# A change to a kernel

A Trainium2 kernel in raw Bass. Each change is traced through the code before it is run; then its result is given, and at the end why.

## The inputs

From the reference program:

~~~python
D_MODEL = 1024
BATCH = 1
SEQ = 128
DEPTH = 2
DEC_BATCH = 1
DEC_SEQ = 128
PAST_LEN = 128
GRID_W = 64
HD = 64
A_HEADS = 8
A_KV_HEADS = 2
A_GROUP = A_HEADS // A_KV_HEADS
WINDOW = 128
BLK = 128
B_HEADS = 4
B_HD = 64
C_HEADS = 8
C_NOPE = 64
C_ROPE = 32
C_V = 64
Q_LORA = 256
KV_LORA = 128
BRANCH_A = A_HEADS * HD
BRANCH_B = B_HEADS * 2 * B_HD
BRANCH_C = C_HEADS * C_V
IN_SPLITS = (A_HEADS * HD, A_KV_HEADS * HD, A_KV_HEADS * HD,
             B_HEADS * 2 * B_HD, B_HEADS * 2 * B_HD, B_HEADS * 2 * B_HD,
             Q_LORA, KV_LORA, C_ROPE, 3 * D_MODEL)
IN_COLS = sum(IN_SPLITS)
N_EXPERTS = 64
TOP_K = 6
N_GROUPS = 8
TOPK_GROUPS = 4
F_EXPERT = 256
F_SHARED = 256
ROUTED_SCALE = 2.5
QBLK = 128
ROPE_BASE = 10000.0
EPS = 1e-6
NEG = -1e30
kernel_name = "hybrid_diffusion_prefix_trunk_step"
~~~

The reference program's inputs, by name, type and shape:

~~~text
x_prompt: float32 [1, 128, 1024]
x_sample: float32 [1, 128, 1024]
cache_swa_k: float32 [1, 2, 128, 2, 64]
cache_swa_v: float32 [1, 2, 128, 2, 64]
cache_dif_k: float32 [1, 2, 128, 4, 2, 64]
cache_dif_v: float32 [1, 2, 128, 4, 128]
cache_mla_ckv: float32 [1, 2, 128, 128]
cache_mla_kpe: float32 [1, 2, 128, 32]
c: float32 [1, 1024]
c_ctx: float32 [1024]
w_mod: float32 [2, 1024, 6144]
b_mod: float32 [2, 6144]
norm_attn_pre: float32 [2, 1024]
norm_attn_post: float32 [2, 1024]
norm_ffn_pre: float32 [2, 1024]
norm_ffn_post: float32 [2, 1024]
w_in: float32 [2, 1024, 5792]
swa_sink: float32 [2, 8]
dif_lq1: float32 [2, 64]
dif_lk1: float32 [2, 64]
dif_lq2: float32 [2, 64]
dif_lk2: float32 [2, 64]
dif_subln: float32 [2, 128]
mla_q_norm: float32 [2, 256]
mla_w_uq: float32 [2, 256, 768]
mla_kv_norm: float32 [2, 128]
mla_w_ukv: float32 [2, 128, 1024]
w_branch_a: float32 [2, 512, 1024]
w_branch_b: float32 [2, 512, 1024]
w_branch_c: float32 [2, 512, 1024]
w_out: float32 [2, 1024, 1024]
router_w: float32 [2, 1024, 64]
router_bias: float32 [2, 64]
moe_w_gate: float32 [2, 64, 1024, 256]
moe_w_up: float32 [2, 64, 1024, 256]
moe_w_down: float32 [2, 64, 256, 1024]
shared_w_gate: float32 [2, 1024, 256]
shared_w_up: float32 [2, 1024, 256]
shared_w_down: float32 [2, 256, 1024]
~~~

## The kernel

This version passes the check below. Parts that the changes do not touch are left out, as marked.

~~~python
import math
from contextlib import ExitStack
import numpy as np
import concourse.bass as bass
from concourse import mybir
from concourse.bass import ds
F32 = mybir.dt.float32
I32 = mybir.dt.int32
U32 = mybir.dt.uint32
ALU = mybir.AluOpType
ACT = mybir.ActivationFunctionType
X = mybir.AxisListType.X
P = 128
D = 1024
KC = D // P
T = 256
DEPTH = 2
# ... lines 18 to 25 left out
N_EXPERTS, N_GROUPS, TOP_K, TOPK_GROUPS, F_EXPERT = 64, 8, 6, 4, 256
ROUTED_SCALE = 2.5
CAP = 64
ROUNDS_OF_8 = CAP // 8
HALF = D // 2
ROW = D + N_EXPERTS
PAIRS = N_EXPERTS // 2
XG = 3
# ... lines 34 to 38 left out
EXPERT_LOADS = 3 * N_EXPERTS
# ... lines 40 to 46 left out
SUMS = 8
ROOT_SCALE = -0.375
Z_JOBS, Z_QC, Z_KVC, Z_VD, Z_GL = 23, 7, 8, 9, 11
# ... lines 50 to 57 stand in the diff
    return job + 1 + (job >= 2) + (job >= Z_KVC)
def rope_tables(dim, rows, first):
    half = dim // 4
    inv = (np.float32(ROPE_BASE) ** (-np.arange(half, dtype=np.float32) / np.float32(half))).astype(np.float32)
    tok = np.arange(P)
    pos = np.stack([tok // GRID_W, tok % GRID_W]).astype(np.float32)
    cos, sin, swap = np.ones((P, P), np.float32), np.zeros((P, P), np.float32), np.zeros((P, P), np.float32)
    for r in range(first, rows):
        j = (r - first) % dim
        axis, i = j // (2 * half), j % (2 * half)
        angle = pos[axis] * inv[i % half]
        cos[r], sin[r] = np.cos(angle), np.sin(angle)
# ... lines 70 to 74 left out
CONSTS = ("ident", "ones", "cos_ab", "sin_ab", "swap_ab", "cos_c", "sin_c", "swap_c")
def constants():
    tables = [np.eye(P, dtype=np.float32), np.ones((P, P), np.float32)]
    tables += rope_tables(HD, P, 0)
# ... lines 79 to 84 stand in the diff
    with ExitStack() as ctx:
        def sb(name, shape, dt=F32):
            return ctx.enter_context(nc.sbuf_tensor(name, shape, dt))
        def sem(name):
            return ctx.enter_context(nc.semaphore(name))
# ... lines 90 to 99 stand in the diff
        parT = sb("parT", [P, PAR_ROWS])
        modT = sb("modT", [P, 48, 2])
        pre1 = sb("pre1", [P, KC, 2])
        pre2 = sb("pre2", [P, KC, 2])
        sums = sb("sums", [P, SUMS])
        roots = sb("roots", [P, SUMS, 3])
        sink = sb("sink", [P, A_HEADS])
        nsink = sb("nsink", [P, A_HEADS])
        rbias = sb("rbias", [P, N_EXPERTS])
        lamc = sb("lamc", [P, 2])
        lame = sb("lame", [P, 4])
        subl = sb("subl", [P, 1])
        condE = sb("condE", [P, KC, 2])
        negm = sb("negm", [P, 2, 4])
        psums = sb("psums", [P, 2, 4])
        sinke = sb("sinke", [P, 2, 4])
# ... lines 116 to 121 stand in the diff
        post_rows = nc.dram_tensor("post_rows", (2, 2, D), F32, kind="Internal").ap()
        table = nc.dram_tensor("h2_table", (T, ROW), F32, kind="Internal").ap()
        region = sb("region", [P, 23936])
        def view(at, *dims):
            n = math.prod(dims)
            v = region[:, at:at + n]
            if len(dims) == 2:
                return v.rearrange("p (a b) -> p a b", a=dims[0])
            if len(dims) == 3:
                return v.rearrange("p (a b c) -> p a b c", a=dims[0], b=dims[1])
            return v
# ... lines 133 to 167 left out
        rw = view(21760, KC, N_EXPERTS)
        postb = view(19456, 2, D)
        xn1 = view(8192, 2, D)
        xn2 = view(6144, 2, D)
        scaled = view(14336, 2, D)
        moe_scaled = view(6144, 2, D)
        h2x = view(3072, 2, ROW)
        xg = view(9216, XG, ROW)
        xe = view(12480, KC, P)
# ... lines 177 to 180 left out
        og = view(14528, D)
        hot = view(15552, T)
        keys = view(15808, T)[0:N_EXPERTS]
        lists = view(16064, CAP)[0:N_EXPERTS]
# ... lines 185 to 190 stand in the diff
        h2T = view(17408, KC, T)
        r_score, r_bias = view(2048, 2, N_EXPERTS), view(2176, 2, N_EXPERTS)
        r_top = view(2304, 2 * N_GROUPS, 8)
        r_gs, r_grep = view(2432, 2, 12), view(2456, 2, 12)
        r_g8, r_gm = view(2480, 2, 8), view(2496, 2, 8)
        r_mask, r_mrep = view(2512, 2, 66), view(2644, 2, 66)
# ... lines 197 to 200 left out
        ring_in = [sem(f"ring_in{i}") for i in range(RING_SLOTS)]
        ring_free = sem("ring_free")
        start_in, consts_in = sem("start_in"), sem("consts_in")
        params_in, weights_in, caches_in, lam_loaded, rw_in = (
            sem("params_in"), sem("weights_in"), sem("caches_in"), sem("lam_loaded"), sem("rw_in"))
        x_ready = sem("x_ready")
        start_tr, cond_exp, cond_ready = sem("start_tr"), sem("cond_exp"), sem("cond_ready")
        params_free, params_tr = sem("params_free"), sem("params_tr")
        mod_done, mod_staged, mod_tr, mod_read, mod_ready = (
            sem("mod_done"), sem("mod_staged"), sem("mod_tr"), sem("mod_read"), sem("mod_ready"))
        sq_ready, ssq_ready, ssq_read, lora_ready = (
            sem("sq_ready"), sem("ssq_ready"), sem("ssq_read"), sem("lora_ready"))
        x_in, post_in, post_sums, rows_out, postb_in = (
            sem("x_in"), sem("post_in"), sem("post_sums"), sem("rows_out"), sem("postb_in"))
        sum_done, xn_ready, xn_tr, h_act, h_dve = (
            sem("sum_done"), sem("xn_ready"), sem("xn_tr"), sem("h_act"), sem("h_dve"))
        z_done, z_ev = sem("z_done"), sem("z_ev")
        prep_done, prep_ev = sem("prep_done"), sem("prep_ev")
        sink_exp = sem("sink_exp")
        lam_dot, lam_exp = sem("lam_dot"), sem("lam_exp")
        scores_done, negm_ready, prob_exp, prob_ready, prob_tr, probT_ready, pv_done, o_ready = (
            sem("scores_done"), sem("negm_ready"), sem("prob_exp"), sem("prob_ready"), sem("prob_tr"),
            sem("probT_ready"), sem("pv_done"), sem("o_ready"))
        od_sum, od_scaled, od_tr, od_ready = sem("od_sum"), sem("od_scaled"), sem("od_tr"), sem("od_ready")
        branch_done, merged_ready = sem("branch_done"), sem("merged_ready")
        wout_done, x1_ready = sem("wout_done"), sem("x1_ready")
        parts_ready, logits_done = sem("parts_ready"), sem("logits_done")
        router_done, route_exp = sem("router_done"), sem("route_exp")
        htok_tr, htok_ready = sem("htok_tr"), sem("htok_ready")
        shid_tr, shid_ready = sem("shid_tr"), sem("shid_ready")
# ... lines 231 to 236 stand in the diff
            sem("xe_tr"), sem("xe_ready"), sem("gu_done"), sem("tanh_ready"), sem("hid_ready"), sem("hid_tr"),
            sem("hidT_ready"), sem("down_done"), sem("og_ready"), sem("hot_ready"))
        comb_done = [sem(f"comb_done{t}") for t in range(2)]
        vector_step = sem("vector_step")
        pass_step, expert_step, tail_step, start_step = (
            sem("pass_step"), sem("expert_step"), sem("tail_step"), sem("start_step"))
        state_out, taken = sem("state_out"), sem("taken")
        y_out = sem("y_out")
# ... lines 245 to 254 left out
        def apart(engine):
            engine.sem_inc(taken, 1)
# ... lines 257 to 288 left out
        def _(pool):
            crow = view(2048, D)
            pool.dma_start(const[:], a["consts"]).then_inc(consts_in, 16)
# ... lines 292 to 301 left out
            for l in range(DEPTH):
# ... lines 303 to 310 left out
                pool.dma_start(rbias[:], at_layer(a["router_bias"], l).broadcast_to([P, N_EXPERTS])).then_inc(params_in, 16)
# ... lines 312 to 337 left out
                apart(pool)
# ... lines 339 to 343 left out
                apart(pool)
                pool.dma_start(rw.rearrange("p k n -> p (k n)"), at_layer(a["w_router"], l).rearrange("o p n -> p (o n)")).then_inc(rw_in, 16)
                def load_post(which):
                    for t in range(2):
                        pool.dma_start(postb[:, t, :], post_rows[which, t:t + 1, :].broadcast_to([P, D])).then_inc(postb_in, 16)
                pool.wait_ge(rows_out, (l + 1) * MOD_BATCH * 16)
                apart(pool)
                load_post(0)
                pool.wait_ge(wout_done, l * 4 + 4)
                apart(pool)
                pool.memset(xg, 0.0).then_inc(xg_set, 1)
# ... lines 355 to 376 stand in the diff
                        pool.indirect_dma_start(xg[:, g % XG, :], None, table, bass.IndirectOffsetOnAxis(ap=row_i[:, g:g + 1], axis=0),
                                                bounds_check=T - 1, oob_is_err=False).then_inc(xg_in[g % XG], 16)
                pool.reg_add(passes, passes, npass)
            pool.wait_ge(state_out, DEPTH * 6 * 16)
            for t, name in enumerate(("y_prompt", "y_sample")):
                pool.wait_ge(x_ready, DEPTH * 2 + t + 1)
                apart(pool)
# ... lines 384 to 386 left out
        def _(pe):
            crow = view(2048, D)
            def transpose(out, in_, n=P):
                return pe.transpose(out, in_, ident[0:n, 0:n])
# ... lines 391 to 397 left out
            for l in range(DEPTH):
# ... lines 399 to 403 left out
                def normalised(call, t, src, bank, frees=0):
                    pe.wait_ge(xn_ready, l * 4 + (2 * call + t + 1))
                    for c in range(KC):
                        last = transpose(PS[:, bank + c // 4, (c % 4) * P:(c % 4 + 1) * P], src[:, t, c * P:(c + 1) * P])
                        if c == 0 and frees:
                            release(last, frees)
                        if c % 4 == 3:
                            last.then_inc(xn_tr, 1)
                def release(first, loads=1):
                    first.then_inc(ring_free, loads)
# ... lines 414 to 561 left out
                pe.matmul(PS[:, 7, 0:T], ones, sq_lora[:, 2, :], start=True, stop=True).then_inc(ssq_ready, 1)
# ... lines 563 to 718 left out
                def router(t):
                    if t:
                        pe.wait_ge(parts_ready, l * 2 + 1)
                    for k in range(KC):
                        tile_ready(t, k)
                        side = (k % 2) * N_EXPERTS
                        last = pe.matmul(PS[side:side + N_EXPERTS, 3, t * P:(t + 1) * P], rw[:, k, :], h2T[:, k, t * P:(t + 1) * P],
                                         start=(k < 2), stop=(k >= KC - 2), skip_group_check=True)
                    last.then_inc(router_done, 1)
                def logits(t):
                    pe.wait_ge(parts_ready, l * 2 + t + 1)
                    pe.matmul(PS[:, 1, t * N_EXPERTS:(t + 1) * N_EXPERTS], partials[:, t, :], stack, start=True, stop=True).then_inc(logits_done, 1)
                def token_rows(t, half):
# ... lines 732 to 746 stand in the diff
                        last = transpose(PS[:, 2 + t, f * P:(f + 1) * P], sh_rows[:, t, f * P:(f + 1) * P])
                    last.then_inc(shid_tr, 1)
                def shared_down(t):
# ... lines 750 to 752 left out
                    pe.wait_ge(htok_ready, l * 4 + 2 * t + 2)
                    for half in range(2):
                        for f in range(2):
                            last = pe.matmul(PS[:, 4 + 2 * t + half, :], shid[:, f, t * P:(t + 1) * P],
                                             down_slot(L_SH + 2)[:, f, half * HALF:(half + 1) * HALF],
                                             start=(f == 0), stop=(f == 1), skip_group_check=True)
                    return last
                normalised(1, 0, xn2, 0, frees=2)
                pe.wait_ge(rw_in, (l + 1) * 16)
# ... lines 762 to 782 stand in the diff
                pe.wait_ge(npass_ready, l + 1)
                apart(pe)
                npass = pe.value_load(npass_i[0:1, 0:1], min_val=1, max_val=4)
                with pe.Fori(0, npass) as p:
                    q = pe.snap(before_l + p)
                    base = pe.snap(rounds + ROUNDS + p * PASS_ROUNDS)
# ... lines 789 to 797 stand in the diff
                                    arrived(n, base)
                                w = ring[:, n % RING_SLOTS, :].rearrange("p (k c) -> p k c", k=4)
                                last = pe.matmul(PS[e * CAP:(e + 1) * CAP, 0, :], xe[:, k, e * CAP:(e + 1) * CAP], w[:, k % 4, :],
                                                 start=(k == 0), stop=(k == KC - 1), skip_group_check=True)
                                if e == 0 and (k == 4 or (k == 0 and g >= 1)):
                                    release(last, 2)
                        last.then_inc(gu_done, 1)
                    def transpose_hidden(g):
# ... lines 806 to 811 stand in the diff
                            arrived(6 * g + 4 + e, base)
                        pe.wait_ge(hidT_ready, pairs + (g + 1))
                        if g >= 1:
                            pe.wait_ge(og_ready, done + 2 * g)
                        for half in range(2):
                            for f in range(2):
                                for e in range(2):
                                    w = down_slot(6 * g + 4 + e)
                                    last = pe.matmul(PS[e * CAP:(e + 1) * CAP, 2 + half, :], hid[:, f, e * CAP:(e + 1) * CAP],
# ... lines 821 to 832 stand in the diff
                    def combine(g, t, frees=0):
                        if t == 0:
                            pe.wait_ge(hot_ready, pairs + (g + 1))
                        for half in range(2):
                            pe.wait_ge(og_ready, done + (2 * g + half + 1))
                            last = pe.matmul(PS[:, 4 + 2 * t + half, :], hot[:, t * P:(t + 1) * P], og[:, half * HALF:(half + 1) * HALF],
                                             start=False, stop=True, skip_group_check=True)
# ... lines 840 to 865 stand in the diff
                pe.reg_add(passes, passes, npass)
        @block.scalar
        def _(act):
            def bank(b):
                return PS[:, b, :]
# ... lines 871 to 876 left out
            for l in range(DEPTH):
# ... lines 878 to 897 left out
                def stage_mod(group):
                    act.wait_ge(mod_done, l * 3 + group + 1)
                    act.activation(mod_rows[:, group, :], bank((1, 5, 6)[group]), ACT.Copy).then_inc(mod_staged, 1)
# ... lines 901 to 903 left out
                for j in range(2):
                    act.activation(qA[:, 2 * j:2 * j + 2, :], halves(projected(j)), ACT.Copy).then_inc(z_ev, 1)
                b = projected(2)
                act.activation(kA[:, 0:T], b[:, 0:T], ACT.Copy).then_inc(z_ev, 1)
                act.activation(vA[:, 0:2, :], halves(b[:, T:2 * T]), ACT.Copy).then_inc(z_ev, 1)
                for j in (3, 4):
                    if j == 4:
                        stage_mod(1)
                    act.activation(qB[:, 2 * j - 6:2 * j - 4, :], halves(projected(j)), ACT.Copy).then_inc(z_ev, 1)
                for j in (5, 6):
                    act.activation(kB[:, 2 * j - 10:2 * j - 8, 0:T], halves(projected(j)), ACT.Copy).then_inc(z_ev, 1)
                act.wait_ge(lam_dot, l + 1)
                act.activation(lame[:, 0:2], lame[:, 2:4], ACT.Exp).then_inc(lam_exp, 1)
                act.activation(qcT, halves(projected(Z_QC)), ACT.Copy).then_inc(z_ev, 1)
                b = projected(Z_KVC)
                act.activation(kvcT, b[:, 0:T], ACT.Copy).then_inc(z_ev, 1)
                act.activation(kC[0:C_QK, 0, 0:T], b[0:C_QK, T:2 * T], ACT.Copy).then_inc(z_ev, 1)
# ... lines 921 to 924 left out
                for j in range(2):
                    act.activation(vB[:, 0:2, j * T:(j + 1) * T], halves(projected(Z_VD + j)), ACT.Copy).then_inc(z_ev, 1)
# ... lines 927 to 948 left out
                def copy_probT(u):
# ... lines 950 to 953 left out
                    act.activation(probT[:, u % 2, 0:n * P], PS[:, 6, 0:n * P], ACT.Copy).then_inc(probT_ready, 1)
# ... lines 955 to 971 left out
                for i in range(2):
                    act.wait_ge(od_tr, l * 2 + i + 1)
                    act.activation(qB[:, 2 * i:2 * i + 2, :], halves(bank(4 + i)), ACT.Copy, scale=subl[:, 0:1]).then_inc(od_ready, 1)
# ... lines 975 to 978 left out
                def residual_sums(t):
                    act.wait_ge(x1_ready, l * 2 + t + 1)
                    sum_of_squares(3 + 2 * t, xr[:, t, :], xn2[:, t, :])
                def take_partials(t):
                    act.wait_ge(router_done, l * 2 + t + 1)
                    act.activation(partials[:, t, :], PS[:, 3, t * P:(t + 1) * P], ACT.Copy).then_inc(parts_ready, 1)
                def take_rows(t, half):
                    act.wait_ge(htok_tr, l * 4 + 2 * t + half + 1)
                    act.activation(h2x[:, t, half * HALF:(half + 1) * HALF], bank(4 + 2 * t + half), ACT.Copy).then_inc(htok_ready, 1)
                def shared_gate(t):
                    act.wait_ge(shared_gu, l * 2 + t + 1)
                    act.activation(sh_th[:, t, :], PS[:, 2 + t, 0:T], ACT.Tanh, scale=0.5).then_inc(shared_tanh, 1)
                def take_shared(t):
                    act.wait_ge(shid_tr, l * 2 + t + 1)
                    act.activation(shid[:, :, t * P:(t + 1) * P], PS[:, 2 + t, 0:2 * P].rearrange("p (f s) -> p f s", f=2), ACT.Copy).then_inc(shid_ready, 1)
                branch_sums(0)
                residual_sums(0)
# ... lines 996 to 1013 stand in the diff
                npass = act.value_load(npass_i[0:1, 0:1], min_val=1, max_val=4)
                with act.Fori(0, npass) as p:
                    q = act.snap(before_l + p)
                    done = act.snap(q * N_EXPERTS)
# ... lines 1018 to 1024 stand in the diff
                            act.wait_ge(hid_ready, done + 2 * g)
                        act.activation(th, PS[:, 0, 0:2 * P], ACT.Tanh, scale=0.5).then_inc(tanh_ready, 1)
                    def take_out(g, half):
                        act.wait_ge(down_done, done + (2 * g + half + 1))
# ... lines 1029 to 1035 stand in the diff
                                take_inputs(g + 1, half)
                        for half in range(2):
                            take_out(g, half)
                for t in range(2):
                    act.wait_ge(comb_done[t], (before_l + npass) * PAIRS)
# ... lines 1041 to 1043 left out
        def _(dve):
            ve = nc.vector
            class Chain:
                def __init__(self, semaphore, base):
                    self.semaphore, self.base, self.n = semaphore, base, 0
                def __call__(self, ins, own=False):
                    self.add(ins)
                    dve.wait_ge(self.semaphore, self.base + self.n)
                    if own:
                        apart(dve)
                def add(self, ins):
# ... lines 1055 to 1066 left out
            for l in range(DEPTH):
                before_l = dve.snap(passes, min_val=0, max_val=8)
                step = Chain(vector_step, l * VECTOR_STEPS)
                def per_column(v, shape, axis):
                    return v.unsqueeze(axis).broadcast_to(shape)
                def rstd(n, src, channels, scratch, eps=EPS):
                    var, y, t = scratch
                    dve.wait_ge(ssq_ready, l * NORMS + n + 1)
                    ve.tensor_scalar(var, src, 1.0 / channels, eps, ALU.mult, ALU.add).then_inc(ssq_read, 1)
# ... lines 1076 to 1099 left out
                def add_normalised(i, t, rows, rows_in, done, eps):
# ... lines 1101 to 1104 left out
                    ve.tensor_tensor(xr[:, t, :], xr[:, t, :], rows[:, t, :], ALU.add).then_inc(done, 1)
                def modulate(call, dst, t, b, scale, shift):
                    dve.wait_ge(xn_tr, l * 8 + (4 * call + 2 * t + 2))
                    for c in range(4, KC):
                        ve.tensor_scalar(dst[:, c, t * P:(t + 1) * P], PS[:, b + 1, (c - 4) * P:(c - 3) * P], scale[:, c, t:t + 1],
                                         shift[:, c, t:t + 1], ALU.mult, ALU.add).then_inc(h_dve, 1)
# ... lines 1111 to 1119 left out
                def mod_add(group, halves):
                    dve.wait_ge(mod_tr, l * 3 + group + 1)
                    src = PS[:, (1, 5, 6)[group], :].rearrange("p (a b g r) -> p a g b r", a=2, b=2, g=4)
                    for a_ in halves:
# ... lines 1124 to 1126 left out
                        ins = ve.tensor_tensor(dst, src[:, a_, :, :, 0:2], bias, ALU.add)
# ... lines 1128 to 1133 left out
                ve.scalar_tensor_tensor(out=pre1[:], in0=modT[:, 8:16, :], scalar=1.0, in1=gain(48), op0=ALU.add, op1=ALU.mult).then_inc(mod_ready, 1)
# ... lines 1135 to 1145 left out
                ve.tensor_copy(kC[C_NOPE:C_QK, :, T:T + P], per_column(b[C_NOPE:C_QK, 2 * P:3 * P], [C_ROPE, C_HEADS, P], 1)).then_inc(prep_ev, 1)
# ... lines 1147 to 1154 left out
                def rotate_heads(i, dst):
                    b = prep(i).rearrange("p (h s) -> p h s", h=4)
                    rotate(dst[:, :, P:T], b, per_column(cst["cos_ab"], [P, 4, P], 1), per_column(cst["sin_ab"], [P, 4, P], 1), rope4).then_inc(prep_ev, 1)
# ... lines 1158 to 1163 left out
                ve.scalar_tensor_tensor(out=pre2[:], in0=modT[:, 32:40, :], scalar=1.0, in1=gain(56), op0=ALU.add, op1=ALU.mult).then_inc(mod_ready, 1)
                dve.wait_ge(post_in, (l + 1) * 16)
                dve.wait_ge(mod_staged, l * 3 + 3)
                for i in range(2):
                    step(ve.tensor_tensor(post_sb[:, i, :], mod_rows[:, 1 + i, i * T:(i + 1) * T], post_pack[:, 2 * i, :], ALU.add))
                    ins = ve.scalar_tensor_tensor(out=post_sb[:, i, :], in0=post_sb[:, i, :], scalar=ROOT_SCALE, in1=post_pack[:, 2 * i + 1, :],
# ... lines 1170 to 1196 left out
                for i in range(2):
                    b = prep(11 + i)[qk].rearrange("p (h s) -> p h s", h=4)
                    rotate(qC[qk, 4 * i:4 * i + 4, P:T], b, per_column(cst["cos_c"][qk, :], [C_QK, 4, P], 1),
                           per_column(cst["sin_c"][qk, :], [C_QK, 4, P], 1), rope4[qk]).then_inc(prep_ev, 1)
# ... lines 1201 to 1228 left out
                def normalise(u):
# ... lines 1230 to 1240 left out
                    ins = ve.tensor_tensor(pr, pr, per_column(r, [P, n, kn], 2), ALU.mult)
                    if br == "B":
                        step(ins)
                        ins = ve.tensor_tensor(prob[:, u % 2, 0:T], prob[:, u % 2, 0:T], prob[:, u % 2, T:2 * T], ALU.add)
# ... lines 1245 to 1259 left out
                for s in range(UNITS + 3):
# ... lines 1261 to 1266 left out
                    if s == UNITS - 1:
# ... lines 1268 to 1270 left out
                        ve.tensor_tensor(od, od, per_column(r, [P, 2 * B_HEADS, P], 2), ALU.mult).then_inc(od_scaled, 1)
# ... lines 1272 to 1274 left out
                for j in range(KC):
# ... lines 1276 to 1281 left out
                    step(ve.tensor_tensor(m, m, merge_t[:, 0, :], ALU.add))
                    ve.tensor_tensor(m, m, merge_t[:, 1, :], ALU.add).then_inc(merged_ready, 1)
                    dve.wait_ge(merged_ready, l * KC + j + 1)
                for t in range(2):
                    add_normalised(2 + 2 * t, t, scaled, 1, x1_ready, 4 * EPS)
                    normalise_x(3 + 2 * t, t, xn2)
                def shared_hidden(t):
                    dve.wait_ge(shared_tanh, l * 2 + t + 1)
                    step(ve.scalar_tensor_tensor(out=sh_th[:, t, :], in0=sh_th[:, t, :], scalar=1.0, in1=PS[:, 2 + t, 0:T], op0=ALU.add, op1=ALU.mult))
                    ve.scalar_tensor_tensor(out=sh_rows[:, t, :], in0=PS[:, 2 + t, T:2 * T], scalar=0.5, in1=sh_th[:, t, :],
# ... lines 1292 to 1298 stand in the diff
                    step(ve.memset(v, -FAR))
                dve.wait_ge(route_exp, l + 1)
                step(ve.tensor_scalar(r_score, r_score, 0.5, 0.5, ALU.mult, ALU.add))
                step(ve.tensor_tensor(r_bias, r_score, per_column(rbias[:], both, 1), ALU.add), own=True)
                for t in range(2):
                    for g in range(N_GROUPS):
                        step.add(ve.max(r_top[:, t * N_GROUPS + g, :], r_bias[:, t, 8 * g:8 * g + 8]))
                dve.wait_ge(vector_step, step.base + step.n)
                tops = r_top.rearrange("p (t g) k -> p t g k", t=2)
                step(ve.tensor_tensor(r_gs[:, :, 0:8], tops[:, :, :, 0], tops[:, :, :, 1], ALU.add), own=True)
                for t in range(2):
                    step.add(ve.max(r_g8[:, t, :], r_gs[:, t, 0:8]))
                dve.wait_ge(vector_step, step.base + step.n)
                step(ve.memset(r_g8[:, :, TOPK_GROUPS:8], -FAR), own=True)
# ... lines 1313 to 1327 stand in the diff
                step(ve.memset(r_m8[:, :, TOP_K:8], -FAR), own=True)
                for t in range(2):
                    step.add(ve.match_replace(out=r_mrep[:, t, :], in_to_replace=r_m8[:, t, :], in_values=r_mask[:, t, :], imm_value=FAR))
                dve.wait_ge(vector_step, step.base + step.n)
                ve.tensor_scalar(sel[:], r_mrep[:, :, 0:N_EXPERTS], FAR / 2, None, ALU.is_ge).then_inc(sel_ready, 1)
                dve.wait_ge(sel_ready, l + 1)
                step(ve.tensor_tensor(gatew[:], r_score, sel[:], ALU.mult))
                step(ve.reduce_sum(r_sum, gatew[:], X))
# ... lines 1336 to 1343 stand in the diff
                    step(ve.scalar_tensor_tensor(out=r_np, in0=r_most, scalar=k * CAP + 0.5, in1=r_np, op0=ALU.is_gt, op1=ALU.add))
                ve.tensor_copy(npass_i[:], r_np).then_inc(npass_ready, 1)
                shared_hidden(1)
                dve.wait_ge(npass_ready, l + 1)
                apart(dve)
                npass = dve.value_load(npass_i[0:1, 0:1], min_val=1, max_val=4)
                dve.sem_inc(params_free, 1)
                assert step.n == VECTOR_STEPS, step.n
                with dve.Fori(0, npass) as p:
                    q = dve.snap(before_l + p)
# ... lines 1354 to 1359 stand in the diff
                            pstep(ve.max(eight, keys), own=True)
                        else:
# ... lines 1362 to 1371 stand in the diff
                        ve.scalar_tensor_tensor(out=act_g, in0=th, scalar=1.0, in1=PS[:, 0, 0:2 * P],
                                                op0=ALU.add, op1=ALU.mult).then_inc(expert_step, 1)
                        dve.wait_ge(expert_step, pairs + (g + 1))
                        for e in range(2):
                            rows = slice(e * CAP, (e + 1) * CAP)
                            ve.scalar_tensor_tensor(out=hid_rows[rows], in0=PS[rows, 0, 2 * P:4 * P],
                                                    scalar=xg[rows, g % XG, D + 2 * g + e:D + 2 * g + e + 1], in1=act_g[rows],
                                                    op0=ALU.mult, op1=ALU.mult).then_inc(hid_ready, 1)
                    def spread(g):
                        if g >= 1:
                            dve.wait_ge(comb_done[1], pairs + g)
                        ve.tensor_scalar(hot, tokkey, keyT[:, g:g + 1], None, ALU.is_equal).then_inc(hot_ready, 1)
# ... lines 1384 to 1386 left out
                    for g in range(PAIRS):
# ... lines 1388 to 1400 left out
def pack_blocks(w):
    out = np.zeros((DEPTH, LOADS, P, 2048), np.float32)
    for l in range(DEPTH):
# ... lines 1404 to 1421 left out
        for half in range(2):
            for b, name in enumerate(("w_branch_a", "w_branch_b", "w_branch_c")):
                put(L_BR + 3 * half + b, w[name][l][:, 512 * half:512 * half + 512])
        gate_up = np.concatenate([w["shared_w_gate"][l], w["shared_w_up"][l]], axis=1)
# ... lines 1426 to 1437 left out
def pack_experts(w):
    gate_up = np.concatenate([w["moe_w_gate"], w["moe_w_up"]], axis=3)
    gate_up = gate_up.reshape(DEPTH, N_EXPERTS, 2, 4, P, 2 * F_EXPERT).transpose(0, 1, 2, 4, 3, 5).reshape(DEPTH, N_EXPERTS, 2, P, 2048)
    down = rows_by_partition(w["moe_w_down"]).reshape(DEPTH, N_EXPERTS, 1, P, 2048)
    return np.ascontiguousarray(np.concatenate([gate_up, down], axis=2))
# ... lines 1443 to 1449 left out
def kernel(**inputs):
# ... lines 1451 to 1453 left out
    tables, lams = constants()
# ... lines 1455 to 1461 left out
    ins = {name: nc.dram_tensor(f"in_{name}", v.shape, mybir.dt.from_np(v.dtype), kind="ExternalInput").ap()
# ... lines 1463 to 1467 left out
~~~

## The check

Each version is built for the chip and then run in the instruction-level simulator with its race detector on. The run must end, and the outputs must be finite and agree with the reference within bounds. A version can fail by a data race, a semaphore race, a deadlock, NaN or inf, wrong values, a read of memory that it has not written, or a refusal by the build. The simulator fills memory that was never written with NaN and refuses most reads of bytes that still belong to an earlier tile.

## Change 1, to the kernel above

~~~diff
--- before.py
+++ after.py
@@ -50,8 +50,8 @@
 PREP_JOBS = 25
 NORMS = 2
 UNITS = 18
-VECTOR_STEPS = 248
-PASS_STEPS = 16
+VECTOR_STEPS = 246
+PASS_STEPS = 17
 TAIL_STEPS = 16
 ATT = [(br, t, g) for br in "ABC" for t, n in ((0, 2), (1, 4)) for g in range(n)]
 def projections_out(job):
@@ -79,6 +79,8 @@
     tables += rope_tables(C_ROPE, C_QK, C_NOPE)
     tables.append(np.tile(T - np.arange(T, dtype=np.float32), (P, 1)))
     tables.append(np.tile(np.eye(N_EXPERTS, dtype=np.float32), (2, 1)))
+    tables.append(np.triu(np.ones((P, P), np.float32), 1))
+    tables.append(np.repeat(T - np.arange(T, dtype=np.float32).reshape(2, P).T, 2, axis=1))
     lam = [[0.8 - 0.6 * math.exp(-0.3 * l), 1.0 - (0.8 - 0.6 * math.exp(-0.3 * l))] for l in range(DEPTH)]
     return np.concatenate(tables, axis=1), np.array(lam, np.float32)
 def hybrid_layers(nc, a, o):
@@ -90,10 +92,10 @@
         PS = ctx.enter_context(nc.psum_tensor("PS", [P, 8, 512], F32))
         ring = sb("ring", [P, RING_SLOTS, 2048])
         xr = sb("xr", [P, 2, D])
-        const = sb("const", [P, len(CONSTS) * P + T + N_EXPERTS])
+        const = sb("const", [P, len(CONSTS) * P + T + N_EXPERTS + P + 4])
         cst = {n: const[:, i * P:(i + 1) * P] for i, n in enumerate(CONSTS)}
         tokkey = const[:, len(CONSTS) * P:len(CONSTS) * P + T]
-        stack = const[:, len(CONSTS) * P + T:]
+        stack, ahead, tok_column = (const[:, len(CONSTS) * P + T:][:, i:i + n] for i, n in ((0, N_EXPERTS), (N_EXPERTS, P), (N_EXPERTS + P, 4)))
         ident, ones = cst["ident"], cst["ones"]
         condT = sb("condT", [P, KC, 32])
         prow = sb("prow", [PAR_ROWS, P])
@@ -116,6 +118,7 @@
         prec = sb("prec", [P, 2, 4])
         sel = sb("sel", [P, 2, N_EXPERTS])
         gatew = sb("gatew", [P, 2, N_EXPERTS])
+        ranks = sb("ranks", [P, 4])
         npass_i = sb("npass_i", [P, 1], I32)
         od_ssq = sb("od_ssq", [P, 2 * B_HEADS])
         od_norm = sb("od_norm", [P, 3, 2 * B_HEADS])
@@ -185,6 +188,7 @@
         keyT = view(16128, PAIRS)
         row_i = view(16160, PAIRS).bitcast(U32)
         shid = view(0, 2, T)
+        first_hot = view(1024, 2, P)
         sh_th = view(5248, 2, T)
         sh_rows = view(16384, 2, T)
         partials = view(16896, 2, P)
@@ -231,6 +235,8 @@
         shared_gu, shared_tanh, shared_hid = sem("shared_gu"), sem("shared_tanh"), sem("shared_hid")
         sel_ready, keys_tr, npass_ready = sem("sel_ready"), sem("keys_tr"), sem("npass_ready")
         xg_set, gw_ready, table_in = sem("xg_set"), sem("gw_ready"), sem("table_in")
+        ranks_done, first_hot_ready, first_done, first_rows = (
+            sem("ranks_done"), sem("first_hot_ready"), sem("first_done"), sem("first_rows"))
         list_ready, list_tr, rows_ready = sem("list_ready"), sem("list_tr"), sem("rows_ready")
         xg_in = [sem(f"xg_in{i}") for i in range(XG)]
         xe_tr, xe_ready, gu_done, tanh_ready, hid_ready, hid_tr, hidT_ready, down_done, og_ready, hot_ready = (
@@ -355,22 +361,28 @@
                 pool.wait_ge(x1_ready, (l + 1) * 2)
                 apart(pool)
                 load_post(1)
-                pool.wait_ge(htok_ready, l * 4 + 4)
+                for t in range(2):
+                    pool.wait_ge(htok_ready, l * 4 + 2 * t + 2)
+                    apart(pool)
+                    pool.dma_start(table[P * t:P * (t + 1), 0:D], h2x[:, t, 0:D]).then_inc(table_in, 16)
                 pool.wait_ge(gw_ready, l + 1)
                 apart(pool)
                 for t in range(2):
-                    pool.dma_start(table[P * t:P * (t + 1), :], h2x[:, t, :]).then_inc(table_in, 16)
+                    pool.dma_start(table[P * t:P * (t + 1), D:ROW], h2x[:, t, D:ROW]).then_inc(table_in, 16)
                 pool.wait_ge(npass_ready, l + 1)
                 apart(pool)
                 npass = pool.value_load(npass_i[0:1, 0:1], min_val=1, max_val=4)
-                pool.wait_ge(table_in, (l + 1) * 32)
+                pool.wait_ge(table_in, (l + 1) * 64)
                 pool.wait_ge(xg_set, l + 1)
                 apart(pool)
                 with pool.Fori(0, npass) as p:
                     q = pool.snap(pool.snap(passes, min_val=0, max_val=8) + p)
-                    pool.wait_ge(rows_ready, q + 1)
+                    pool.wait_ge(first_rows, q + 1)
                     apart(pool)
                     for g in range(PAIRS):
+                        if g == 1:
+                            pool.wait_ge(rows_ready, q + 1)
+                            apart(pool)
                         if g >= XG:
                             pool.wait_ge(hid_ready, q * N_EXPERTS + 2 * (g - XG + 1))
                             apart(pool)
@@ -732,15 +744,16 @@
                     for c in range(4):
                         last = transpose(PS[:, 4 + 2 * t + half, c * P:(c + 1) * P], h2T[:, 4 * half + c, t * P:(t + 1) * P])
                     last.then_inc(htok_tr, 1)
-                def shared_gate_up(t):
-                    for k in range(KC):
+                def shared_gate_up(t, steps=range(KC)):
+                    for k in steps:
                         if t == 0 and k % 4 == 0:
                             arrived(L_SH + k // 4)
                         last = pe.matmul(PS[:, 2 + t, :], h2T[:, k, t * P:(t + 1) * P], wide(L_SH + k // 4)[:, k % 4, :],
                                          start=(k == 0), stop=(k == KC - 1))
                         if t == 1 and k == 4:
                             release(last)
-                    last.then_inc(shared_gu, 1)
+                    if k == KC - 1:
+                        last.then_inc(shared_gu, 1)
                 def shared_transposes(t):
                     pe.wait_ge(shared_hid, l * 2 + t + 1)
                     for f in range(2):
@@ -762,21 +775,28 @@
                 router(0)
                 for half in range(2):
                     token_rows(0, half)
-                shared_gate_up(0)
+                shared_gate_up(0, range(3))
+                normalised(1, 1, xn2, 6)
+                shared_gate_up(0, range(3, 5))
                 logits(0)
-                normalised(1, 1, xn2, 6)
                 router(1)
-                token_rows(1, 0)
+                shared_gate_up(0, range(5, 6))
                 logits(1)
-                token_rows(1, 1)
-                shared_transposes(0)
+                shared_gate_up(0, range(6, KC))
+                for half in range(2):
+                    token_rows(1, half)
                 shared_gate_up(1)
                 pe.wait_ge(sel_ready, l + 1)
                 release(pe.matmul(PS[:, 0, 0:N_EXPERTS], ones, sel[:, 0, :], start=True, stop=False))
                 pe.matmul(PS[:, 0, 0:N_EXPERTS], ones, sel[:, 1, :], start=False, stop=True)
-                for t in range(2):
-                    last = transpose(PS[0:N_EXPERTS, 0, P + t * P:P + (t + 1) * P], sel[:, t, :])
+                r0 = N_EXPERTS
+                pe.matmul(PS[:, 0, r0:r0 + 2], ahead, sel[:, 0, 0:2], start=True, stop=True, skip_group_check=True)
+                pe.matmul(PS[:, 0, r0 + 2:r0 + 4], ahead, sel[:, 1, 0:2], start=True, stop=False, skip_group_check=True)
+                pe.matmul(PS[:, 0, r0 + 2:r0 + 4], ones, sel[:, 0, 0:2], start=False, stop=True, skip_group_check=True).then_inc(ranks_done, 1)
+                for t in range(2):
+                    last = transpose(PS[0:N_EXPERTS, 1, P + t * P:P + (t + 1) * P], sel[:, t, :])
                 last.then_inc(keys_tr, 1)
+                shared_transposes(0)
                 shared_down(0)
                 shared_transposes(1)
                 release(shared_down(1))
@@ -789,9 +809,18 @@
                     done = pe.snap(q * N_EXPERTS)
                     pairs = pe.snap(q * PAIRS)
                     pe_gathers = [pe.snap(q * (16 * len(range(i, PAIRS, XG)))) for i in range(XG)]
+                    def transpose_lists():
+                        pe.wait_ge(list_ready, q + 1)
+                        apart(pe)
+                        for e in range(2):
+                            last = pe.matmul(PS[e * CAP:(e + 1) * CAP, 2, 0:PAIRS], lists, ident[0:N_EXPERTS, e:N_EXPERTS:2],
+                                             start=True, stop=True)
+                        last.then_inc(list_tr, 1)
                     def gate_up(g):
                         pe.wait_ge(xe_ready, done + (2 * g + 2))
                         for k in range(KC):
+                            if g == 0 and k == 3:
+                                transpose_lists()
                             for e in range(2):
                                 n = 6 * g + 2 * (k // 4) + e
                                 if k % 4 == 0:
@@ -806,6 +835,8 @@
                         pe.wait_ge(hid_ready, done + (2 * g + 2))
                         for f in range(2):
                             last = transpose(PS[:, 0, f * P:(f + 1) * P], hid_rows[:, f * P:(f + 1) * P])
+                            if f == 0 and g == 0:
+                                release(last, 2)
                         last.then_inc(hid_tr, 1)
                     def down(g):
                         for e in range(2):
@@ -821,12 +852,13 @@
                                                      w[:, f, half * HALF:(half + 1) * HALF], start=(f == 0), stop=(f == 1), skip_group_check=True)
                             last.then_inc(down_done, 1)
                     def transpose_inputs(g, half, frees=0):
+                        bank = 3 if g == 0 and half else 1
                         if half == 0:
                             pe.wait_ge(xg_in[g % XG], pe_gathers[g % XG] + 16 * (g // XG + 1))
-                        if g >= 1 or half:
+                        if g >= 1:
                             pe.wait_ge(xe_ready, done + (2 * g + half))
                         for c in range(4):
-                            last = transpose(PS[:, 1, c * P:(c + 1) * P], xg[:, g % XG, (4 * half + c) * P:(4 * half + c + 1) * P])
+                            last = transpose(PS[:, bank, c * P:(c + 1) * P], xg[:, g % XG, (4 * half + c) * P:(4 * half + c + 1) * P])
                             if c == 0 and frees:
                                 release(last, frees)
                         last.then_inc(xe_tr, 1)
@@ -840,26 +872,27 @@
                             if half == 0 and frees:
                                 release(last, frees)
                         last.then_inc(comb_done[t], 1)
-                    pe.wait_ge(list_ready, q + 1)
-                    apart(pe)
-                    for e in range(2):
-                        last = pe.matmul(PS[e * CAP:(e + 1) * CAP, 0, 0:PAIRS], lists, ident[0:N_EXPERTS, e:N_EXPERTS:2],
-                                         start=True, stop=True)
-                    last.then_inc(list_tr, 1)
+                    pe.wait_ge(first_hot_ready, (q + 1) * 4)
+                    for t in range(2):
+                        last = pe.matmul(PS[:, 1, 0:2], first_hot[:, t, :], tok_column[:, 2 * t:2 * t + 2], start=(t == 0), stop=(t == 1))
+                    last.then_inc(first_done, 1)
                     for half in range(2):
                         transpose_inputs(0, half)
-                    for g in range(PAIRS):
+                    gate_up(0)
+                    transpose_hidden(0)
+                    down(0)
+                    for half in range(2):
+                        transpose_inputs(1, half)
+                    for g in range(1, PAIRS):
                         more = g + 1 < PAIRS
                         gate_up(g)
                         if more:
                             transpose_inputs(g + 1, 0, frees=2)
-                        if g >= 1:
-                            combine(g - 1, 0, frees=0 if more else 2)
+                        combine(g - 1, 0, frees=0 if more else 2)
                         transpose_hidden(g)
                         if more:
                             transpose_inputs(g + 1, 1)
-                        if g >= 1:
-                            combine(g - 1, 1)
+                        combine(g - 1, 1)
                         down(g)
                     for t in range(2):
                         combine(PAIRS - 1, t, frees=0 if t else 2)
@@ -996,18 +1029,18 @@
                 branch_sums(1)
                 modulate(1, h2T, 0, 0, pre2, modT[:, 24:32, :], KC)
                 take_partials(0)
+                residual_sums(1)
                 for half in range(2):
                     take_rows(0, half)
-                residual_sums(1)
-                shared_gate(0)
                 modulate(1, h2T, 1, 6, pre2, modT[:, 24:32, :], 4)
                 take_partials(1)
                 act.wait_ge(logits_done, l * 2 + 2)
                 act.activation(r_score, bank(1)[:, 0:2 * N_EXPERTS].rearrange("p (t e) -> p t e", t=2), ACT.Tanh, scale=0.5).then_inc(route_exp, 1)
+                shared_gate(0)
                 for half in range(2):
                     take_rows(1, half)
+                shared_gate(1)
                 take_shared(0)
-                shared_gate(1)
                 take_shared(1)
                 act.wait_ge(npass_ready, l + 1)
                 apart(act)
@@ -1018,7 +1051,7 @@
                     pairs = act.snap(q * PAIRS)
                     def take_inputs(g, half):
                         act.wait_ge(xe_tr, done + (2 * g + half + 1))
-                        act.activation(xe[:, 4 * half:4 * half + 4, :].rearrange("p k s -> p (k s)"), bank(1), ACT.Copy).then_inc(xe_ready, 1)
+                        act.activation(xe[:, 4 * half:4 * half + 4, :].rearrange("p k s -> p (k s)"), bank(3 if g == 0 and half else 1), ACT.Copy).then_inc(xe_ready, 1)
                     def half_tanh(g):
                         act.wait_ge(gu_done, pairs + (g + 1))
                         if g >= 1:
@@ -1029,7 +1062,12 @@
                         act.activation(og[:, half * HALF:(half + 1) * HALF], bank(2 + half), ACT.Copy).then_inc(og_ready, 1)
                     for half in range(2):
                         take_inputs(0, half)
-                    for g in range(PAIRS):
+                    half_tanh(0)
+                    for half in range(2):
+                        take_out(0, half)
+                    for half in range(2):
+                        take_inputs(1, half)
+                    for g in range(1, PAIRS):
                         half_tanh(g)
                         if g + 1 < PAIRS:
                             for half in range(2):
@@ -1292,7 +1330,6 @@
                                             op0=ALU.mult, op1=ALU.mult).then_inc(shared_hid, 1)
                 dve.wait_ge(mod_ready, (l + 1) * 2)
                 modulate(1, h2T, 1, 6, pre2, modT[:, 24:32, :])
-                shared_hidden(0)
                 both = [P, 2, N_EXPERTS]
                 FAR = 3.0e38
                 for v in (r_gs[:, :, 8:12], r_mask[:, :, N_EXPERTS:N_EXPERTS + 2]):
@@ -1313,15 +1350,11 @@
                 for t in range(2):
                     step.add(ve.match_replace(out=r_grep[:, t, :], in_to_replace=r_g8[:, t, :], in_values=r_gs[:, t, :], imm_value=FAR))
                 dve.wait_ge(vector_step, step.base + step.n)
-                step(ve.tensor_scalar(r_gm, r_grep[:, :, 0:8], FAR / 2, None, ALU.is_ge))
-                grouped = [P, 2, N_GROUPS, 8]
-                for t in range(2):
-                    step(ve.tensor_tensor(r_mask[:, t, 0:N_EXPERTS].rearrange("p (g k) -> p g k", g=8), r_bias[:, t, :].rearrange("p (g k) -> p g k", g=8),
-                                          per_column(r_gm[:, t, :], grouped[0:1] + grouped[2:], 2), ALU.mult))
-                step(ve.tensor_scalar(r_gm, r_gm, 1e30, -1e30, ALU.mult, ALU.add))
-                for t in range(2):
-                    v = r_mask[:, t, 0:N_EXPERTS].rearrange("p (g k) -> p g k", g=8)
-                    step(ve.tensor_tensor(v, v, per_column(r_gm[:, t, :], grouped[0:1] + grouped[2:], 2), ALU.add), own=True)
+                step(ve.tensor_scalar(r_gm, r_grep[:, :, 0:8], FAR / 2, 2e30, ALU.is_ge, ALU.mult))
+                for t in range(2):
+                    grouped = [P, N_GROUPS, 8]
+                    step(ve.scalar_tensor_tensor(out=r_mask[:, t, 0:N_EXPERTS].rearrange("p (g k) -> p g k", g=8), in0=per_column(r_gm[:, t, :], grouped, 2),
+                                                 scalar=-1e30, in1=r_bias[:, t, :].rearrange("p (g k) -> p g k", g=8), op0=ALU.add, op1=ALU.min), own=True)
                 for t in range(2):
                     step.add(ve.max(r_m8[:, t, :], r_mask[:, t, 0:N_EXPERTS]))
                 dve.wait_ge(vector_step, step.base + step.n)
@@ -1336,8 +1369,11 @@
                 step(ve.reciprocal(r_sum, r_sum))
                 step(ve.tensor_scalar(r_sum, r_sum, 0.5 * ROUTED_SCALE, None, ALU.mult))
                 ve.tensor_tensor(h2x[:, :, D:ROW], gatew[:], per_column(r_sum, both, 2), ALU.mult).then_inc(gw_ready, 1)
+                shared_hidden(0)
+                dve.wait_ge(ranks_done, l + 1)
+                step(ve.tensor_scalar(ranks[:], PS[:, 0, N_EXPERTS:N_EXPERTS + 4], -1.0, float(T), ALU.mult, ALU.add))
                 dve.wait_ge(keys_tr, l + 1)
-                step(ve.tensor_tensor(keys, PS[0:N_EXPERTS, 0, P:P + T], tokkey[0:N_EXPERTS], ALU.mult))
+                step(ve.tensor_tensor(keys, PS[0:N_EXPERTS, 1, P:P + T], tokkey[0:N_EXPERTS], ALU.mult))
                 step(ve.reduce_max(r_most, PS[:, 0, 0:N_EXPERTS], X))
                 step(ve.tensor_scalar(r_np, r_most, CAP + 0.5, 1.0, ALU.is_gt, ALU.add))
                 for k in (2, 3):
@@ -1354,6 +1390,12 @@
                     done = dve.snap(q * N_EXPERTS)
                     pairs = dve.snap(q * PAIRS)
                     pstep = Chain(pass_step, q * PASS_STEPS)
+                    for j in range(4):
+                        t, e = divmod(j, 2)
+                        ve.tensor_scalar(first_hot[:, t, e * CAP:(e + 1) * CAP], tokkey[:, 0:CAP], ranks[:, j:j + 1], sel[:, t, e:e + 1],
+                                         ALU.is_equal, ALU.mult).then_inc(first_hot_ready, 1)
+                    dve.wait_ge(first_hot_ready, (q + 1) * 4)
+                    apart(dve)
                     for r in range(ROUNDS_OF_8):
                         eight = lists[:, 8 * r:8 * r + 8]
                         if r < ROUNDS_OF_8 - 1:
@@ -1362,10 +1404,14 @@
                             ve.max(eight, keys).then_inc(list_ready, 1)
                             dve.wait_ge(list_ready, q + 1)
                             apart(dve)
+                        if r == 0:
+                            dve.wait_ge(first_done, q + 1)
+                            ve.tensor_scalar(row_i[:, 0:1], PS[:, 1, 0:1], -1.0, float(T), ALU.mult, ALU.add).then_inc(first_rows, 1)
                         pstep(ve.match_replace(out=keys, in_to_replace=eight, in_values=keys, imm_value=0.0), own=True)
                     dve.wait_ge(list_tr, q + 1)
-                    pstep(ve.tensor_copy(keyT, PS[:, 0, 0:PAIRS]))
-                    ve.tensor_scalar(row_i, keyT, -1.0, float(T), ALU.mult, ALU.add).then_inc(rows_ready, 1)
+                    pstep(ve.tensor_copy(keyT, PS[:, 2, 0:PAIRS]))
+                    ve.tensor_scalar(row_i[:, 1:PAIRS], keyT[:, 1:PAIRS], -1.0, float(T), ALU.mult, ALU.add).then_inc(rows_ready, 1)
+                    pstep(ve.tensor_scalar(ranks[:], ranks[:], float(CAP), None, ALU.add))
                     assert pstep.n == PASS_STEPS, pstep.n
                     def hidden(g):
                         dve.wait_ge(tanh_ready, pairs + (g + 1))
~~~

### Trace

1. Hunks in order.
 - `VECTOR_STEPS` goes 248→246, `PASS_STEPS` 16→17.
 - `const` gains 132 columns (`ahead`, `tok_column`). `ranks` [P,4] and `first_hot` (region 1024..1279) are new, with four new semaphores.
 - Pool splits the table store into 0:D and D:ROW, waits `table_in` 64, and gathers pair 0 on `first_rows`.
 - PE splits `shared_gate_up(0)`, adds rank matmuls (bank 0, columns 64:68), moves the `sel` transposes to bank 1 and `shared_transposes(0)` later.
 - In the pass, list transposes go to bank 2 inside `gate_up(0)`, a ring release moves, input 0 half 1 uses bank 3, and pair 0 is peeled.
 - ACT is reordered to match. DVE gets a new mask formula, a later `shared_hidden(0)`, `ranks`, `first_hot` and an early `row_i[:, 0:1]`.

2. Step constants. In the layer, the old mask used 1+2+1+2 = 6 steps and the new one uses 1+2 = 3; `ranks` adds 1, so 248−6+3+1 = 246. In the pass, 7 `max`, 8 `match_replace`, 1 `keyT` and 1 `ranks` add give 17. Both asserts hold.

3. Mask values. `r_gm` is 2e30 or 0. Adding −1e30 gives ±1e30, and `min` with `r_bias` gives the bias or −1e30. Columns 64:66 still hold −FAR. Same meaning as before.

4. Constants. Widths are 1024+256+64+128+4 = 1476, in the order in which `constants()` appends them. `ahead` is strictly upper, so `ahead.T @ sel` counts earlier selected tokens. For t=1 the `ones` matmul adds all of `sel[:, 0]`. `ranks` = 256−rank, and `tokkey[:, i]` = 256−i, so equality picks slot = rank. After `+CAP`, rank 64+slot matches in the second pass. `tok_column` columns are t0,t0,t1,t1, so the matmul yields 256−token, or 0 for an empty slot; `row_i` becomes the token, or 256, which `bounds_check=T - 1` skips. Eight-at-a-time maxima list tokens in the same ascending order, so `keyT[:, 0]` agrees with the early row.

5. Bank 0 flags. Does `start=True` at columns 66:68 spoil a partial sum? The Trainium skill's PSUM page has `first_mm` clear bits over the whole bank, not data. The counts group (0:64) and columns 64:66 are closed by then; only 66:68 accumulates afterwards, its bits freshly set. The sums survive.

6. Split `shared_gate_up(0)`: k = 0–2, 3–4, 5, 6–7 in bank 2. Between them PE writes banks 6/7 (`normalised`), 1 (`logits`) and 3 (`router`), never 2. Arrivals are at k=0 and k=4, and `shared_gu` increments only at k=7. `router(1)` waits `parts_ready` l*2+1 before reusing bank 3; `logits(1)` waits for the second take before `shared_gate_up(1)` overwrites bank 3. `token_rows(1)` reuses 6/7 after `tile_ready(1,k)` in `router(1)`.

7. Could the prologue deadlock? ACT does `take_partials(0)` (after `router(0)`), `residual_sums(1)` (DVE only), then `take_rows(0)`; PE needs `xn_ready` from that chain. ACT's `shared_gate(0)` sits after `route_exp`, and PE finishes k=7 after `logits(1)`. DVE reaches `sel_ready` without `shared_hidden(0)`. PE then does ranks and `keys_tr` before `shared_transposes(0)`, which waits `shared_hid`, set after `gw_ready`. ACT has `shared_gate(1)` before `take_shared(0)`, and PE issues `shared_gate_up(1)` first. No cycle.

8. `sel` transposes in bank 1: ACT read bank 1 for `r_score` before `route_exp`, which precedes `sel_ready`. DVE reads bank 0 after `ranks_done` while PE is in bank 1, and reads `keys` after `keys_tr`. No shared bank at one time.

9. Table. `htok_ready` 2t+2 covers both halves of `h2x[:, t, 0:D]`; D:ROW comes after `gw_ready`. Four DMAs times 16 make 64, and only the full total is waited for.

10. Pass start. DVE's four `first_hot` writes precede PE's wait of (q+1)*4. PE writes bank 1 columns 0:2 and increments `first_done`; DVE reads them and increments `first_rows`; the gather raises `xg_in[0]`; then `transpose_inputs(0, 0)` overwrites bank 1. That chain closes the dropped bank conflict. In a second pass PE reaches the `first_hot` matmul after the earlier pass's combines, so xg slots and `row_i[:, 0:1]` are free. Pool reads column 0 while DVE writes columns 1:32: distinct bytes. Pair 1 waits `rows_ready`.

11. Bank 3 for input 0 half 1. Earlier readers are `take_shared(1)` in the first pass (the `shid_ready` wait lies in omitted lines of `shared_down`) and `take_out(31, 1)` later, closed by `combine`'s `og_ready`. `down(0)` rewrites bank 3 after `gate_up(0)` waited `xe_ready` done+2.

12. Bank 2 for lists. Does `down(0)` overwrite it before `keyT` is copied? `transpose_hidden(0)` waits `hid_ready`, which DVE raises in `hidden(0)` after the `keyT` step completed. Closed. PE's mid-`gate_up` wait on `list_ready` needs only `first_done`, already given.

13. Peeled pair 0. ACT: tanh 0, `take_out(0)`, inputs 1. PE: gate, hidden, down 0, inputs 1. They match. `transpose_inputs(1, 1)` waits done+3, raised by `take_inputs(1, 0)`. From g=1 the order is unchanged; the omitted DVE loop does not change.

14. Ring releases. For pair 0: k==4 frees 2, the hidden transpose frees 2 after every gate read, and g=1 k==0 frees the two down loads. For 1..30 `transpose_inputs` frees 2; for 31, `combine(30, 0)`. The total is still 192.

15. `first_hot` memory. `shid` ends at 512, `r_score` starts at 2048. Attention views at 1024 are omitted. `ranks` and `sel` are both fp32 pointer scalars, legal together. The added tensors hold 544 bytes per partition; `RING_SLOTS` is not printed, so the sum cannot be formed.

16. Weighing. No fault is established. The riskiest new access is the bank 1 `first_hot` result being overwritten, closed by `pe.wait_ge(xg_in[g % XG], ...)` behind `first_rows`. Residual doubt is SBUF space and omitted views. The forecast is a pass.

Verdict before the run: it passes the check (chance of passing: 80 in 100).

### Result

The version passed the check. It also gave the right result on a Trainium2 chip.

## Why change 1 passed

A near version deadlocked:

~~~text
DeadlockException: Deadlock detected!
simulate(): machine quiescent with 23 timeline(s) still parked — deadlock:
  core 0 I-11312: parked on SemWait { wait: SyncWait { sync_type: semaphore, id: 190, ant_name: Some("list_tr"), wait_mode: sem_ge_reg, wait_value: None, wait_reg: Some("DVE_tmp_11219") }, receive_overhead_ns: 7 }
  core 0 I-1228: parked on SemWait { wait: SyncWait { sync_type: semaphore, id: 188, ant_name: Some("first_rows"), wait_mode: sem_ge_reg, wait_value: None, wait_reg: Some("Pool_tmp_1225") }, receive_overhead_ns: 8 }
[cut]
~~~

From that version to this one:

~~~diff
--- before.py
+++ after.py
@@ -52,5 +52,5 @@
 UNITS = 18
 VECTOR_STEPS = 246
-PASS_STEPS = 18
+PASS_STEPS = 17
 TAIL_STEPS = 16
 ATT = [(br, t, g) for br in "ABC" for t, n in ((0, 2), (1, 4)) for g in range(n)]
@@ -1407,5 +1407,5 @@
                         if r == 0:
                             dve.wait_ge(first_done, q + 1)
-                            pstep(ve.tensor_scalar(row_i[:, 0:1], PS[:, 1, 0:1], -1.0, float(T), ALU.mult, ALU.add), own=True)
+                            ve.tensor_scalar(row_i[:, 0:1], PS[:, 1, 0:1], -1.0, float(T), ALU.mult, ALU.add).then_inc(first_rows, 1)
                         pstep(ve.match_replace(out=keys, in_to_replace=eight, in_values=keys, imm_value=0.0), own=True)
                     dve.wait_ge(list_tr, q + 1)
~~~

The change is most easily broken in the early gather of pair 0, a new loop across three engines. Pool starts it only at `pool.wait_ge(first_rows, q + 1)`. PE reaches `transpose_lists()` only inside `gate_up(0)`, after `transpose_inputs(0, half)` has waited for that gather on `xg_in[0]`. DVE copies `keyT` only after `list_tr`.

What keeps it moving is that DVE, at `r == 0` and before it needs `list_tr`, waits `first_done`, writes `row_i[:, 0:1]` and ends that instruction with `.then_inc(first_rows, 1)`. The gather, the input transposes, the list matmuls and `list_tr` follow.

The near version wrapped the same instruction in `pstep(..., own=True)`, so its completion went to `pass_step`, which is why its `PASS_STEPS` was 18. No printed line then raised `first_rows`. The message shows the two parked waits that this implies: I-1228 on `first_rows` with a Pool register, and I-11312 on `list_tr` with a DVE register. That PE was parked on `xg_in[0]` is likely; the message is cut before naming it.

The rule comes from the code and the message: a wait passes only if some instruction raises that very semaphore. The `.then_inc` also orders the row write before Pool's read and, through the gather, DVE's read of bank 1 before PE overwrites it.

The trace in hindsight. Step 10 decided it: it follows `first_hot_ready`, `first_done`, `first_rows` and `xg_in[0]`, the chain that the near version cut. Steps 12 and 13 close the rest of the loop. Recounted: 248−6+3+1 = 246; 7+8+1+1 = 17; 4 DMAs of 16 make 64; ring releases are 4 for pair 0, 6 for each of the 31 later pairs and 2 at the end, 192; SBUF growth is 132·4+16 = 544 bytes.

Step 6 (`tile_ready`), step 11 (the `shid_ready` wait), step 13 (the DVE loop) and step 15 (attention views) rest partly on left-out lines. The pass settles the doubts over SBUF space and over those views for this version.

To carry over. When a change lets a consumer start early on a new semaphore, find the instruction that raises that exact semaphore, and check that its engine reaches it before waiting for anything that depends on the consumer. A step helper that raises its own counter does not stand in for it.
